# A change to a kernel

A Trainium2 kernel in Tile. Each change is traced through the code before it is run; then its result is given, and at the end why.

## The inputs

From the reference program:

~~~python
D_MODEL = 1024
BATCH = 1
SEQ = 1024
DEPTH = 1
GLA_HEADS = 4
GLA_DK = D_MODEL // 2 // GLA_HEADS
GLA_DV = D_MODEL // GLA_HEADS
GLA_RANK = 16
GLA_GATE_NORM = 16.0
GDN_HEADS = 8
GDN_DK = D_MODEL // GDN_HEADS
GDN_DV = D_MODEL // GDN_HEADS
CONV_K = 4
CHUNK = 64
D_FF = 4 * D_MODEL
EPS = 1e-6
GLA_QK = GLA_HEADS * GLA_DK
GLA_V = GLA_HEADS * GLA_DV
GDN_QK = GDN_HEADS * GDN_DK
GDN_V = GDN_HEADS * GDN_DV
GDN_CONV_DIM = 2 * GDN_QK + GDN_V
IN_WIDTHS = (GLA_QK, GLA_QK, GLA_V, GLA_V, GLA_RANK,
             GDN_CONV_DIM, GDN_V, GDN_HEADS, GDN_HEADS,
             D_MODEL, D_MODEL)
IN_DIM = 2 * GLA_QK + 2 * GLA_V + GLA_RANK + GDN_CONV_DIM + GDN_V + 2 * GDN_HEADS + 2 * D_MODEL
kernel_name = 'hybrid_gla_gdn_gated_merge_block'
_drawn_inputs = setup_inputs
def setup_inputs(seed: int = 0) -> dict:
    key = jax.random.key(seed)
    ks = jax.random.split(key, 24)
    L, D = DEPTH, D_MODEL
    f32 = jnp.float32
    def nrm(k, shape, scale):
        return jax.random.normal(k, shape, f32) * scale
    def gain(k, n):
        return 1.0 + 0.02 * jax.random.normal(k, (L, n), f32)
    dt = jnp.exp(jax.random.uniform(ks[13], (L, GDN_HEADS), f32, np.log(1e-3), np.log(1e-1)))
    return {
        'x': jax.random.normal(ks[0], (BATCH, SEQ, D), f32),
        'c': jax.random.normal(ks[1], (BATCH, D), f32),
        'ada_w': nrm(ks[2], (L, D, 6 * D), D ** -0.5),
        'ada_b': nrm(ks[3], (L, 6 * D), 0.02),
        'pre_mix_w': gain(ks[4], D),
        'post_mix_w': gain(ks[5], D),
        'pre_mlp_w': gain(ks[6], D),
        'post_mlp_w': gain(ks[7], D),
        'w_in': nrm(ks[8], (L, D, IN_DIM), D ** -0.5),
        'gla_w_lr': nrm(ks[9], (L, GLA_RANK, GLA_QK), GLA_RANK ** -0.5),
        'gla_b_lr': nrm(ks[10], (L, GLA_QK), 0.1),
        'gla_onorm_w': gain(ks[11], GLA_DV),
        'gdn_conv_w': nrm(ks[12], (L, CONV_K, GDN_CONV_DIM), CONV_K ** -0.5),
        'gdn_a_log': jnp.log(jax.random.uniform(ks[14], (L, GDN_HEADS), f32, 1.0, 16.0)),
        'gdn_dt_bias': dt + jnp.log(-jnp.expm1(-dt)),
        'gdn_onorm_w': gain(ks[15], GDN_DV),
        'w_branch_gla': nrm(ks[16], (L, GLA_V, D), GLA_V ** -0.5),
        'w_branch_gdn': nrm(ks[17], (L, GDN_V, D), GDN_V ** -0.5),
        'w_out': nrm(ks[18], (L, D, D), D ** -0.5),
        'mlp_w1': nrm(ks[19], (L, D, D_FF), D ** -0.5),
        'mlp_w2': nrm(ks[20], (L, D_FF, D), D_FF ** -0.5),
    }
def setup_inputs(seed=0):
    import zlib
    import numpy as np
    out = dict(_drawn_inputs(seed))
    spreads = {}
    factors = {'pre_mix_w': 3.241,
     'post_mix_w': 4.996,
     'pre_mlp_w': 19.06,
     'post_mlp_w': 24.034,
     'gla_onorm_w': 31.208,
     'gdn_onorm_w': 32.409,
     'gla_b_lr': 3.012}
    for name, (base, spread) in spreads.items():
        noise = np.random.default_rng([zlib.crc32(name.encode()), seed]).standard_normal(out[name].shape)
        drawn = base * np.exp(spread * noise) if base else spread * noise
        out[name] = __import__('jax').numpy.asarray(drawn.astype(out[name].dtype))
    for name, factor in factors.items():
        out[name] = (out[name] * factor).astype(out[name].dtype)
    return out
~~~

## The kernel

This version passes the check below. Parts that the changes do not touch are left out, as marked.

~~~python
from contextlib import ExitStack, nullcontext
import concourse.bass as bass
import concourse.tile as tile
from concourse import mybir
from concourse.masks import make_identity
from concourse._compat import with_exitstack
F32 = mybir.dt.float32
F32R = mybir.dt.float32r
I32 = mybir.dt.int32
U32 = mybir.dt.uint32
AF = mybir.ActivationFunctionType
ALU = mybir.AluOpType
# ... lines 13 to 21 left out
class InOrder:
    def __init__(self, tc, engine):
        self.tc, self.engine, self.strict, self.last, self.recent = tc, engine, False, None, None
    def __getattr__(self, name):
        fn = getattr(self.engine, name)
# ... lines 27 to 37 left out
def block_kernel(ctx: ExitStack, tc: tile.TileContext, x, c, ada_w, ada_b, pre_mix_w, post_mix_w,
                 pre_mlp_w, post_mlp_w, w_in, gla_w_lr, gla_b_lr, gla_onorm_w, gdn_conv_w, gdn_a_log,
                 gdn_dt_bias, gdn_onorm_w, w_branch_gla, w_branch_gdn, w_out, mlp_w1, mlp_w2, out, dbg=None):
# ... lines 41 to 43 left out
    w_out, mlp_w1, mlp_w2, out = w_out[0], mlp_w1[0], mlp_w2[0], out[0]
    cp = ctx.enter_context(tc.tile_pool(name="cp", bufs=1))
    sm = ctx.enter_context(tc.tile_pool(name="sm", bufs=3))
    w4 = ctx.enter_context(tc.tile_pool(name="w4", bufs=1))
# ... lines 48 to 51 left out
    V, A, G, T = engines = [InOrder(tc, e) for e in (nc.vector, nc.scalar, nc.gpsimd, nc.tensor)]
# ... lines 53 to 58 left out
    def t4(shape=(128, 1024), dt=F32, p="t", tag="w4"):
        return w4.tile(list(shape), dt, tag=tag, name=nm(p), bufs=tag_bufs[tag])
    def pmt():
        return pm.tile([128, 1024], F32, tag="pm", name=nm("pm"))
    def pat(shape=(128, 512)):
        return pa.tile(list(shape), F32, tag="pa", name=nm("pa"))
# ... lines 65 to 91 left out
        A.activation(t, ps, AF.Tanh, scale=0.5)
# ... lines 93 to 96 left out
        A.activation(dst, src, AF.Tanh, scale=0.5)
# ... lines 98 to 118 left out
    ident = cp.tile([128, 128], F32, name="ident")
# ... lines 120 to 154 left out
        for kp in range(4):
# ... lines 156 to 173 left out
        A.activation(xT[i], xs[i], AF.Square, accum_out=ssq[:, i:i + 1])
# ... lines 175 to 227 left out
        for _ in range(n):
            T.transpose(ap, ident, ident)
    cols, ps, ps2 = pat(), pmt(), pmt()
# ... lines 231 to 265 left out
    ps, ps2 = pmt(), pmt()
# ... lines 267 to 292 left out
    def at(dt, fn):
        agenda.append((clock[0] + dt, len(agenda) + uid[0] * 100000, fn))
        agenda.sort(key=lambda e: e[:2])
        uid[0] += 1
    def run_due():
        while agenda and agenda[0][0] <= clock[0]:
            fn = agenda.pop(0)[2]
# ... lines 300 to 377 left out
        ps = pmt()
# ... lines 379 to 383 left out
        for _ in range(n):
# ... lines 385 to 441 left out
        for hf in range(2):
# ... lines 443 to 523 left out
                V.tensor_copy(dst, z["ps"][:, i * 64:(i + 1) * 64])
            dump("beta", beta)
            dump("gc", gc)
        for t, fn in ((3, g3), (4, g4), (5, g5), (6, g6), (8, g8), (9, g9), (10, g10), (12, g12), (13, g13),
                      (24, lambda: G.dma_start(decB, dec_d.partition_broadcast(128)))):
# ... lines 529 to 539 left out
        for t, fn in ((32, lr_high), (40, lr_low), (48, wlr_split)):
# ... lines 541 to 549 left out
        A.activation(y, ps, AF.Copy, scale=ccol[:, 3 * 24 + 8 + h:3 * 24 + 8 + h + 1])
# ... lines 551 to 570 left out
    def token_sums(sq, dst, dt, add=0.0):
# ... lines 572 to 592 left out
        G.affine_select(out=r3(Dk[h]), in_=r3(Dk[h]), compare_op=ALU.is_ge, fill=-1e30, base=0,
                        pattern=[[0, 8], [1, 128]], channel_multiplier=-1)
    def key_head(h, k, on, tr, sq, ex, gram, times_):
# ... lines 596 to 600 left out
        def squares(hf):
            if not hf:
                z["tok"] = t4(p="ktok")
            pt = z.pop(hf)
# ... lines 605 to 632 left out
        for hf in range(2):
# ... lines 634 to 653 left out
        ps = pat()
# ... lines 655 to 731 left out
    def gdn_head(h, then=None):
        begin = clock[0]
        def on(t, fn):
            at(begin + t - clock[0], fn)
# ... lines 736 to 766 left out
        def conv_silu(ps, ct, t, late=0):
# ... lines 768 to 788 left out
        def att(hf):
            if not hf:
                z["att"] = t4(p="attT")
            pt = pat()
            for i in range(4):
                sl = slice((hf * 4 + i) * 128, (hf * 4 + i + 1) * 128)
# ... lines 795 to 832 left out
        def c0(t):
            sl = slice(t * 128, (t + 1) * 128)
# ... lines 835 to 847 left out
        def c2(t):
            sl = slice(t * 128, (t + 1) * 128)
# ... lines 850 to 879 left out
        def scale():
            V.tensor_tensor(r3(c["ob"]), r3(c["ob"]), colb(c["rf"], 8), ALU.mult)
        def fin(hf):
            pt, h_ = pat(), slice(hf * 512, (hf + 1) * 512)
# ... lines 884 to 936 left out
    def gla_head(hh):
# ... lines 938 to 953 left out
        def scores(hf):
            pt = pat()
# ... lines 956 to 975 left out
        def ktr(hf):
            pt = pat()
# ... lines 978 to 1009 left out
        def state(t):
            st, sl = c["st"], slice(t * 128, (t + 1) * 128)
# ... lines 1012 to 1021 left out
        def step(t):
            sl = slice(t * 128, (t + 1) * 128)
# ... lines 1024 to 1052 left out
        def fin(ft, g, half):
            if not half:
                c["pt"] = t4((128, 512), p="obT")
            pt = c["pt"]
# ... lines 1057 to 1064 left out
        def fin_pe(ft, g):
            pt, s_ = pat(), sg[ft][:, g * 512:(g + 1) * 512]
# ... lines 1067 to 1079 left out
    def branch_gate():
        for j, ps in enumerate(dense_n(8, h_rhs)):
            s_ = t4(p="sig")
            A.activation(s_, ps, AF.Tanh, scale=0.5)
# ... lines 1084 to 1086 left out
    ADA = ((2048, 16, 72, None), (3072, 24, None, sh2), (4096, 32, None, am2), (5120, 40, 80, None))
    adat = {}
    def ada_rest(n):
        i, k = divmod(n, 8)
        raw = t4(p="araw", tag="sl")
# ... lines 1092 to 1103 left out
    def ada_total(i):
        _, b0, w0, dst = ADA[i]
# ... lines 1106 to 1112 left out
        def total():
            z["ps"] = pat()
            T.matmul(z["ps"][:, 0:32], quad.rearrange("p a b -> p (a b)"), r, start=True, stop=True)
        def columns():
            o = small(8, "gcol", 1) if dst is None else dst
            for c in range(4):
                q = slice(32 * c, 32 * c + 32)
                V.tensor_tensor(o[q], z["ps"][q, 0:32].rearrange("p (t c) -> p c t", c=4)[:, c], bias[q], ALU.add)
            if dst is None:
                V.tensor_tensor(o, o, vcol[:, w0:w0 + 8], ALU.mult)
                at(10, lambda: ada_row(i, o))
            elif dst is am2:
# ... lines 1125 to 1129 left out
    def ada_row(i, g):
        ps, row = pat(), sm.tile([128, 256], F32, tag="gst", name=nm("grow"), bufs=3)[:, 0:128]
        T.transpose(ps[0:8, 0:128], g, ident)
# ... lines 1133 to 1138 left out
        G.affine_select(out=causal, in_=causal, compare_op=ALU.is_ge, fill=0.0, base=0,
                        pattern=[[1, 128]], channel_multiplier=-1)
# ... lines 1141 to 1146 left out
    def on(t, fn):
        at(begin + t - clock[0], fn)
# ... lines 1149 to 1155 left out
    for h, ps in enumerate(dense_n(6, h_rhs), 2):
# ... lines 1157 to 1175 left out
    for j, _ in enumerate(branch_gate()):
# ... lines 1177 to 1193 left out
    sub, add, mul = ALU.subtract, ALU.add, ALU.mult
    HALF = (slice(0, 512), slice(512, 1024))
    FULL = slice(0, 1024)
    def tt(E, o, a, b, op):
        return E.tensor_tensor(o, a, b, op)
    def pair_tile(p, tag="w4", dt=F32):
        return t4((128, 2, 512), dt, p, tag)
# ... lines 1201 to 1203 left out
    def st(t, fn):
        at(stage0[0] + t - clock[0], fn)
    z_ = [[None] * 4 for _ in range(2)]
    class Branch:
# ... lines 1208 to 1210 left out
        def load_x(self, key, tag="w4"):
            ka, tb = key
            self.x[key] = []
            for kp in range(2):
                t = pair_tile("xq", tag)
                DMA.dma_start(t, self.o_d[2 * ka + kp][:, :, HALF[tb]].rearrange("f p q -> p f q"))
# ... lines 1217 to 1221 left out
        def load_w(self, key, ring=False):
            if ring:
                r_ = rp.tile([128, 4, 512], F32, tag="raw", name=nm("raw"))
                ka, cb = key
                DMA.dma_start(r_, self.w[ka * 512:(ka + 1) * 512, HALF[cb]].rearrange("(k p) c -> p k c", p=128))
                self.q[key] = [r_[:, :, h * 256:(h + 1) * 256] for h in range(2)]
            else:
                self.q[key] = [t4((128, 4, 256), p="wq") for _ in range(2)]
                for h in range(2):
                    DMA.dma_start(self.q[key][h], self.src(key, h))
        def add_w(self, key, other):
            for h in range(2):
                G.dma_start(self.q[key][h], self.src(other, h), accum_op=ALU.add)
# ... lines 1235 to 1238 left out
        def x_cast(self, p, key, kp):
            o = self.xo[p, kp] = [pair_tile("oH", dt=F32R), pair_tile("oL", dt=F32R)]
            A.copy(o[0], self.x[key][kp])
        def x_low(self, p, key, kp):
            H, L = self.xo[p, kp]
            tt(V, L, self.x[key][kp], H.bitcast(F32), sub)
        def w_cast(self, p, key, h):
            o = self.wo[p, h] = [t4((128, 4, 256), F32R, "wB", "wt") for _ in range(2)]
            A.copy(o[0], self.q[key][h])
        def w_low(self, p, key, h):
            H, L = self.wo[p, h]
            tt(V, L, self.q[key][h], H.bitcast(F32), sub)
        def x_t2(self, kp):
            t = self.x.setdefault("t2", [None, None])
            t[kp] = pair_tile("xq")
            tt(V, t[kp], self.x[Q22][kp], self.x[Q12][kp], sub)
        def w_neg(self, p, key, h):
            H, L = self.wo[p, h]
            A.activation(L, H.bitcast(F32), AF.Copy, scale=-1.0)
            G.dma_start(L, self.src(key, h), accum_op=ALU.add)
        def load_s(self, cb, tb, h):
            s_ = self.s[cb, tb, h] = pair_tile("sl", "sl")
            DMA.dma_start(s_, sig_d[self.i][2 * cb + h][:, :, HALF[tb]].rearrange("f p q -> p f q"))
        def product(self, p, ps, start):
            for j in range(4):
                for k in range(4):
# ... lines 1265 to 1267 left out
                    o = ps[j // 2][:, HALF[j % 2]]
# ... lines 1269 to 1273 left out
    def r2(ps):
        return ps.rearrange("p (a b) -> p a b", a=2)
# ... lines 1276 to 1282 left out
    def rows_of(r, gated=True):
        for kp in range(2):
            r += [(25 + kp, "x_sum", Q21, Q21, "t2", kp),
                  (26 + kp, "x_cast", "P4", Q21, kp), (27 + kp, "x_low", "P4", Q21, kp),
                  (33 + kp, "x_cast", "P5", Q12, kp), (34 + kp, "x_low", "P5", Q12, kp),
                  (41 + kp, "x_cast", "P3", Q22, kp), (42 + kp, "x_low", "P3", Q22, kp)]
        for h in range(2):
            r += [(32 + 2 * h, "w_cast", "P5", A21, h), (36 + 2 * h, "w_low", "P5", A21, h),
                  (38 + 4 * h, "w_cast", "P3", A12, h), (44 + 3 * h, "w_low", "P3", A12, h)]
# ... lines 1292 to 1294 left out
        return sorted(r, key=lambda e: e[0])
    def split_raw(r, p, key, c0, c1, dma=True, lag=2):
        for h, c_ in ((0, c0), (1, c1)):
            r += [(c_, "w_cast", p, key, h), (c_ + (1 if dma else lag), "w_neg" if dma else "w_low", p, key, h)]
    def gla_plan():
# ... lines 1300 to 1302 left out
        split_raw(r, "P2", A12, -10, -7)
        split_raw(r, "P1", A11, -3, 1)
        split_raw(r, "P4", A22, 22, 25, False, 4)
        for kp in range(2):
            r += [(-6 + kp, "x_cast", "P2", Q21, kp), (-5 + kp, "x_low", "P2", Q21, kp),
                  (-1 + kp, "x_cast", "P1", Q11, kp), (kp, "x_low", "P1", Q11, kp),
                  (1 + kp, "x_sum", Q12, Q12, Q11, kp), (3 + kp, "x_t2", kp), (5 + kp, "x_sum", Q11, "t2", Q11, kp),
                  (8 + kp, "x_cast", "P6", "t2", kp), (9 + kp, "x_low", "P6", "t2", kp),
                  (8 + 2 * kp, "w_sum", A11, A21, A11, kp), (10 + kp, "w_cast", "P6", A11, kp), (12 + kp, "w_low", "P6", A11, kp),
                  (14 + kp, "w_sum", A12, A12, A11, kp), (15 + kp, "w_sum", A11, A22, A11, kp),
                  (17 + kp, "x_cast", "P7", Q11, kp), (18 + kp, "x_low", "P7", Q11, kp),
                  (19 + kp, "w_cast", "P7", A11, kp), (20 + kp, "w_low", "P7", A11, kp)]
        return rows_of(r)
    def next_plan(gated):
        r = [(-28, "load_w", A11, True), (-26, "load_x", Q12), (-24, "load_x", Q11), (-20, "load_w", A12), (-17, "load_x", Q21),
             (-18, "load_w", A21), (-12, "load_x", Q22), (-10, "add_w", A21, A22), (-7, "load_w", A22, True)]
        split_raw(r, "P2", A12, -11, -7)
        split_raw(r, "P1", A11, -3, 1)
        split_raw(r, "P4", A22, 21, 25, False)
        for kp in range(2):
            r += [(-18 + kp, "x_sum", Q12, Q12, Q11, kp),
                  (-7 + kp, "x_cast", "P2", Q21, kp), (-6 + kp, "x_low", "P2", Q21, kp),
                  (-4 + 2 * kp, "x_t2", kp),
                  (1 + kp, "x_cast", "P1", Q11, kp), (2 + kp, "x_low", "P1", Q11, kp),
                  (4 + kp, "w_sum", A11, A21, A11, kp), (6 + kp, "x_sum", Q11, "t2", Q11, kp),
                  (9 + kp, "x_cast", "P6", "t2", kp), (10 + kp, "x_low", "P6", "t2", kp),
                  (18 + kp, "x_cast", "P7", Q11, kp), (19 + kp, "x_low", "P7", Q11, kp),
                  (9 + kp, "w_cast", "P6", A11, kp), (12 + 2 * kp, "w_low", "P6", A11, kp),
                  (15 + kp, "w_sum", A12, A12, A11, kp), (18 + kp, "w_sum", A11, A22, A11, kp),
                  (19 + kp, "w_cast", "P7", A11, kp), (21 + 2 * kp, "w_low", "P7", A11, kp)]
# ... lines 1333 to 1335 left out
    def gla_read(p, ps, h):
        pv, u = r2(ps[h]), ga.u
        if p in ("P2", "P6", "P7"):
            y = u[p, h] = pair_tile("U", "hd" if p == "P2" else "w4")
            A.copy(y, pv)
            return
        cb, tb = {"P1": (0, 0), "P4": (1, 0), "P5": (1, 1), "P3": (0, 1)}[p]
        s_ = ga.s.pop((cb, tb, h))
        if p == "P4":
            y = pair_tile("z")
            V.scalar_tensor_tensor(y, s_, 1.0, pv, add, mul)
        else:
            y = u[{"P1": "P2", "P5": "P7", "P3": "P6"}[p], h]
            tt(V, y, pv, y, add)
            V.scalar_tensor_tensor(y, s_, 1.0, y, add, mul)
        z_[tb][2 * cb + h] = y
    def md_read(p, ps, h):
        pv, u = r2(ps[h]), md.u
        if p in ("P2", "P6", "P7"):
            y = u[p, h] = pair_tile("U", {"P2": "hd", "P6": "sl", "P7": "w4"}[p])
            A.copy(y, pv)
            return
        cb, tb = {"P1": (0, 0), "P4": (1, 0), "P5": (1, 1), "P3": (0, 1)}[p]
        if p == "P4":
            y = pair_tile("U", "hd")
            A.activation(y, pv, AF.Tanh, scale=0.5)
        else:
            y = u.pop(({"P1": "P2", "P5": "P7", "P3": "P6"}[p], h))
            tt(V, y, pv, y, add)
            at(1, lambda: A.activation(y, y, AF.Tanh, scale=0.5))
        at(3, lambda: DMA.dma_start(sig_d[1][2 * cb + h][:, :, HALF[tb]].rearrange("f p q -> p f q"), y))
    def z_add(tb, kp, y):
        tt(V, zf(tb, kp), zf(tb, kp), y, add)
    def gdn_read(p, ps, h):
        pv, u = r2(ps[h]), gd.u
        if p in ("P2", "P6", "P7"):
            y = u[p, h] = pair_tile("U", "hd" if p == "P2" else "w4")
            A.copy(y, pv)
        elif p == "P1":
            y = u["P2", h]
            tt(V, y, pv, y, add)
            V.scalar_tensor_tensor(y, gd.s.pop((0, 0, h)), 1.0, y, add, mul)
            at(9 - 2 * h, lambda: z_add(0, h, y))
        elif p == "P4":
            s_ = gd.s.pop((1, 0, h))
            V.scalar_tensor_tensor(s_, s_, 1.0, pv, add, mul)
            z_add(0, 2 + h, s_)
        else:
            cb = int(p == "P5")
            y = u["P7" if cb else "P6", h]
            tt(V, y, pv, y, add)
            V.scalar_tensor_tensor(y, gd.s.pop((cb, 1, h)), 1.0, y, add, mul)
            z_add(1, 2 * cb + h, y)
            for i in range(2):
                dump("mT", zf(1, 2 * cb + h)[:, i], lambda t, i=i: t[(4 * cb + 2 * h + i) * 128:(4 * cb + 2 * h + i + 1) * 128, HALF[1]])
    def branch(b, read):
        ps = None
        for p in ORDER:
            start = p in ("P2", "P1", "P5")
            if start:
                ps = [pmt(), pmt()]
# ... lines 1397 to 1399 left out
    wx, ww, bq = {}, {}, {}
    B11, B12, B21, B22 = (0, 0), (0, 1), (1, 0), (1, 1)
    def wo_ring(kp):
        raw = rp.tile([128, 2, 1024], F32, tag="raw", name=nm("raw"))
        DMA.dma_start(raw, w_out[kp * 256:(kp + 1) * 256, :].rearrange("(k p) c -> p k c", p=128))
        bq[B11, kp], bq[B12, kp] = raw[:, :, HALF[0]], raw[:, :, HALF[1]]
    def wo_quad(key, kp, tag):
        t = bq[key, kp] = pair_tile("wq", tag)
        DMA.dma_start(t, w_out[512 + kp * 256:768 + kp * 256, HALF[key[1]]].rearrange("(k p) c -> p k c", p=128))
    def b_sum(o, a, b, kp):
        if (o, kp) not in bq:
            bq[o, kp] = pair_tile("wq")
        tt(V, bq[o, kp], bq[a, kp], bq[b, kp], sub)
    sumx = [None, None]
    def aq(key, kp):
        return sumx[kp] if key == "s1" else z_[key[0]][2 * key[1] + kp]
    def a_sum(o, a, b, kp, op=sub):
        if o == "s1":
            sumx[kp] = pair_tile("xq")
        tt(V, aq(o, kp), aq(a, kp), aq(b, kp), op)
    def a_cast(p, key, kp):
        wx[p, kp] = [pair_tile("mH", dt=F32R), pair_tile("mL", dt=F32R)]
        A.copy(wx[p, kp][0], aq(key, kp))
    def a_low(p, key, kp):
        tt(V, wx[p, kp][1], aq(key, kp), wx[p, kp][0].bitcast(F32), sub)
# ... lines 1425 to 1430 stand in the diff
    def out_plan():
# ... lines 1432 to 1447 stand in the diff
                  (25 + kp, b_cast, "P3", B22, kp), (26 + kp, b_low, "P3", B22, kp),
# ... lines 1449 to 1455 stand in the diff
        for j in range(4):
            c_ = slice(j * 128, j * 128 + 128)
            for k in range(4):
                (xH, xL), (wH, wL) = wx[p, k // 2], ww[p, k // 2]
                mmc(ps[j], xH[:, k % 2, c_], wH[:, k % 2], start and k == 0, False, not start)
                mmc(ps[j], xH[:, k % 2, c_], wL[:, k % 2], False, False, not start)
                mmc(ps[j], xL[:, k % 2, c_], wH[:, k % 2], False, k == 3, not start)
                if k % 2:
                    tick()
# ... lines 1465 to 1476 left out
    ORDER = ("P2", "P1", "P6", "P7", "P4", "P5", "P3")
# ... lines 1478 to 1480 left out
    gw1 = t4(p="gw1", tag="hd")
    st(G0 + 52, lambda: DMA.dma_start(gw1, gw_d[0].partition_broadcast(128)))
# ... lines 1483 to 1486 left out
    F = [[None] * 4 for _ in range(2)]
    ops = {}
    def split_op(key, src, kps=(0, 1), tag="w4"):
        for kp in kps:
            H, L = ops[key, kp] = [pair_tile("o" + key, tag, F32R) for _ in range(2)]
            A.copy(H, src[kp])
            tt(V, L, src[kp], H.bitcast(F32), sub)
    va, vb = [small(8, "va") for _ in range(2)], [small(4, "vb") for _ in range(2)]
    Y, xrs, xhs = {}, {}, {}
    def load_x(t):
        xrs[t] = t4(p="xr", tag="sl" if t % 4 < 2 else "w4")
        LD.dma_start(xrs[t], x[t * 128:(t + 1) * 128, :])
    def square(hf, c, j, src):
        if c == 0 and hf == 0:
            out_ = Y["jk"][:, j % 2]
        else:
            if 4 * hf + j not in xhs:
                xhs[4 * hf + j] = t4(p="xh")
            out_ = xhs[4 * hf + j][:, HALF[c]]
# ... lines 1506 to 1512 stand in the diff
        tt(V, v, va[hf][:, a:a + n], va[hf][:, 4 + a:4 + a + n], add)
        V.tensor_scalar(v, v, 1.0 / D, 4 * EPS, ALU.mult, ALU.add)
        rn[hf, a] = rsqrt(v, n)
    def residual(hf, j, a):
        xr, r_ = xrs[4 * hf + j], rn[hf, a][:, j - a:j - a + 1]
        for c in range(2):
            V.scalar_tensor_tensor(xr[:, HALF[c]], Y[hf, c, j // 2][:, j % 2], r_, xr[:, HALF[c]], mul, add)
        dump("x1", xr, lambda y: y[(4 * hf + j) * 128:(4 * hf + j + 1) * 128, :])
        at(2, lambda: LD.dma_start(out[(4 * hf + j) * 128:(4 * hf + j + 1) * 128, :], xr))
    def square2(hf, j):
        A.activation(xhs[4 * hf + j], xrs[4 * hf + j], AF.Square, accum_out=vb[hf][:, j:j + 1])
    def norm2(hf, a, n):
        v = small(n, "cw")
        V.tensor_scalar(v, vb[hf][:, a:a + n], 1.0 / D, EPS, ALU.mult, ALU.add)
        r_ = rsqrt(v, n)
# ... lines 1528 to 1543 stand in the diff
    y_d = [dr.tile([7, 128, 2, 512], F32, name=f"y_d{c}") for c in range(NC_)]
    u_d = [dr.tile([128, 512], F32, name=f"u_d{g}") for g in range(NG)]
    def prod1(ps, w, key, first):
        for k in range(4):
            H, L = ops[key, k // 2]
            wh, wl, xh, xl = w[:, 0, k], w[:, 1, k], H[:, k % 2], L[:, k % 2]
            mmc(ps, wh, xh, first and k == 0, False, not first)
            mmc(ps, wh, xl, False, False, not first)
            mmc(ps, wl, xh, False, k == 3, not first)
            if k % 2:
                tick()
    def w_high(src):
        w = t4((128, 2, 4, 128), F32R, "w1", "wt")
        A.copy(w[:, 0], src)
# ... lines 1558 to 1563 left out
            ring.append(rp.tile([128, 2, 8, 128], F32, tag="raw", name=nm("raw")))
        raw1[g] = ring[g % 4 // 2][:, g % 2]
        LD.dma_start(raw1[g], mlp_w1[:, g * 256:g * 256 + 128].rearrange("(k p) c -> p k c", p=128))
    w1 = {}
    def prep_pass1(g, k, dt):
        src = raw1[g][:, 4 * k:4 * k + 4, :]
        def high():
            w1[g, k] = w_high(src)
        at(dt, high)
        at(dt + 1, lambda: w_low(w1[g, k], src))
# ... lines 1574 to 1599 stand in the diff
        on(t, lambda a=a: square2(0, a))
# ... lines 1601 to 1643 stand in the diff
            ops[key, kp] = [pair_tile("o" + key, tag, F32R) for _ in range(2)]
            A.copy(ops[key, kp][0], src[kp])
        def low(key, src, kp):
            H, L = ops[key, kp]
            tt(V, L, src[kp], H.bitcast(F32), sub)
        def steps(key, o, a, b, tag="w4"):
            if a:
                yield lambda: tt(V, o[0], a[0], b[0], sub)
                yield lambda: (tt(V, o[1], a[1], b[1], sub), cast(key, o, 0, tag))
            else:
                yield lambda: cast(key, o, 0, tag)
            yield lambda: (low(key, o, 0), cast(key, o, 1, tag))
            yield lambda: low(key, o, 1)
        for s_ in (("B22", b22, None, None, "hd"), ("T1", b12, b12, b11), ("T2", b12, b22, b12), ("T3", b11, b12, b11),
                   ("T4", b21, b21, b12)):
            yield from steps(*s_)
    todo = []
    def some(n):
        for _ in range(min(n, len(todo))):
            todo.pop(0)()
# ... lines 1664 to 1671 left out
    def prep_pass2(g):
# ... lines 1673 to 1678 left out
        return [lambda: tt(V, q[1, 0], q[1, 0], q[1, 1], add),
                lambda: (tt(V, q[0, 0], q[1, 0], q[0, 0], sub), high("P5", q[1, 0])),
                lambda: (high("P6", q[0, 0]), low("P5", q[1, 0])),
                lambda: (low("P6", q[0, 0]), tt(V, q[1, 0], q[1, 1], q[0, 0], sub)),
                lambda: (high("P7", q[1, 0]), tt(V, q[0, 1], q[0, 1], q[0, 0], sub), high("P4", q[1, 1])),
                lambda: (low("P7", q[1, 0]), high("P3", q[0, 1])),
                lambda: low("P4", q[1, 1]),
                lambda: low("P3", q[0, 1])]
    uys = {}
    def load_uy(g):
# ... lines 1689 to 1695 stand in the diff
        at(2, lambda: LD.dma_start(dst, src))
    for n, (g, k) in enumerate(PASS1):
        if n + 2 < len(PASS1):
            prep_pass1(*PASS1[n + 2], 0)
        if n % 2 and n // 2 + 4 < NG:
            at(0, lambda n=n: load_pass1(n // 2 + 4))
        if n == 22:
            load_pass2(0, [t4((128, 4, 256), p="raw", tag="sl") for _ in range(2)])
        elif n in (27, 30):
# ... lines 1705 to 1709 left out
        if n == 30:
            p1 = prep_pass2(1)
            for j in range(4):
                at(j, p1.pop(0))
        if n < 30:
            at(0, lambda: some(1))
            if n % 2:
                at(1, lambda: some(1))
        if n == len(PASS1) - 1:
# ... lines 1719 to 1725 stand in the diff
        else:
            prod1(acc1[g], w1.pop((g, 1)), "B21", False)
            A.activation(uy1[g][:, 1], acc1.pop(g), AF.Relu)
            A.activation(uy1[g][:, 1], uy1[g][:, 1], AF.Square)
            store(y_d[g // 2][0, :, g % 2, :], uy1.pop(g)[:, 1])
    BANK = {"P6": "b", "P5": "c", "P3": "c", "P7": "d", "P4": "d"}
    OPS1 = {"P6": "T2", "P7": "T3", "P5": "T1", "P4": "T4", "P3": "B22"}
    state = {}
    def banks_of(g):
        s_ = state[g] = {}
        p = [pat() for _ in range(3)] if g % 2 else [pmt()]
        if g % 2:
            s_["b"], s_["c"], s_["d"] = p
        else:
            q_ = pmt()
            s_["b"], s_["c"], s_["d"] = p[0][:, HALF[0]], p[0][:, HALF[1]], q_[:, HALF[0]]
        s_["y2"], s_["yx"] = pair_tile("y2"), pair_tile("yx")
        s_["uy"] = uys.pop(g)
# ... lines 1744 to 1746 left out
    def done(g, key):
        s_ = state[g]
        u2, y11 = s_["uy"][:, 0], s_["uy"][:, 1]
        y21, y22, y12 = s_["y2"][:, 0], s_["y2"][:, 1], s_["yx"][:, 0]
        if key == "P6":
            tt(V, u2, s_["b"], u2, add)
        elif key == "P7":
            tt(V, y22, s_["d"], u2, add)
        elif key == "P5":
            tt(V, y22, s_["c"], y22, add)
            relu2(y22)
        elif key == "P4":
# ... lines 1759 to 1763 left out
    def sums_y(g):
        s_ = state[g]
        c, e = g // 2, g % 2
        y11 = s_["uy"][:, 1]
# ... lines 1768 to 1772 left out
        sa, sb = pair_tile("sa"), pair_tile("sb")
# ... lines 1774 to 1779 left out
    def product1(g, key):
        s_ = state[g]
        prod1(s_[BANK[key]], w2p.pop((g, key)), OPS1[key], key not in ("P3", "P4"))
        at(0, lambda: done(g, key))
    GROUPS = ((0,), (1, 2), (3, 4), (5, 6))
    ORD = ("P1", "P2", "P5", "P3", "P6", "P7", "P4")
    SLOT = {"P1": 0, "P2": 1, "P4": 2, "P5": 3, "P6": 4, "P7": 5, "P3": 6}
    seq = [(gi, key, c) for gi, grp in enumerate(GROUPS) for key in ORD for c in grp]
    yo, wop, wb = {}, {}, {}
    def load_w2(c, top):
        if top:
            r_ = rp.tile([128, 2, 1024], F32, tag="raw", name=nm("raw"))
            LD.dma_start(r_, mlp_w2[c * 512:(c + 1) * 512, :].rearrange("(g a p) d -> a p g d", g=2, a=2)[0])
            wb[c, "11"], wb[c, "12"] = r_[:, :, HALF[0]], r_[:, :, HALF[1]]
        else:
            for j, h_ in enumerate(HALF):
                b_ = wb[c, f"2{j + 1}"] = pair_tile("wb")
                LD.dma_start(b_, mlp_w2[c * 512:(c + 1) * 512, h_].rearrange("(g a p) d -> a p g d", g=2, a=2)[1])
    def load_y(n):
        _, key, c = seq[n]
        H, L = yo[n] = pair_tile("yH", "w4", F32R), pair_tile("yL", "w4", F32R)
        LD.dma_start(L.bitcast(F32), y_d[c][SLOT[key]])
    def high_y(n):
        H, L = yo[n]
        A.copy(H, L.bitcast(F32))
    def low_y(n):
        H, L = yo[n]
        tt(V, L, L.bitcast(F32), H.bitcast(F32), sub)
    WSRC = {"P1": "11", "P2": "21", "P5": "12", "P3": "22", "P6": "12", "P7": "11", "P4": "21"}
    def sum_w(n):
        _, key, c = seq[n]
        o, a, b = {"P5": ("12", "12", "11"), "P6": ("12", "22", "12"), "P7": ("11", "12", "11"),
                   "P4": ("21", "21", "12")}.get(key, (None,) * 3)
        if o:
            tt(V, wb[c, o], wb[c, a], wb[c, b], sub)
    def high_w(n):
        _, key, c = seq[n]
        H, L = wop[n] = pair_tile("w2", "wt", F32R), pair_tile("w2", "wt", F32R)
        A.copy(H, wb[c, WSRC[key]])
    def low_w(n):
        _, key, c = seq[n]
        H, L = wop[n]
        tt(V, L, wb[c, WSRC[key]], H.bitcast(F32), sub)
    def stage(n, offs, fn):
        if n + offs < len(seq):
            fn(n + offs)
# ... lines 1826 to 1842 left out
    some(len(todo))
    banks_of(0)
    ahead2 = p1
    product1(0, "P6")
    for g in range(NG):
# ... lines 1848 to 1859 left out
        product1(g, "P7")
        product1(g, "P5")
        if g + 1 < NG:
            banks_of(g + 1)
            product1(g + 1, "P6")
        product1(g, "P4")
        product1(g, "P3")
        for j, fn in enumerate(sums_y(g)):
            at(3 + j, fn)
    gw2 = [None]
    big = [pmt(), pmt()]
    yacc = [t4(p="ya") for _ in range(NT)]
    pend = {}
    def read(gi, key, i, ps):
        a_, h_ = {"P2": (i, 0), "P5": (4 + i, 1), "P3": (i, 1), "P6": (i, 1), "P7": (4 + i, 1), "P4": (4 + i, 0)}[key]
        dst = yacc[a_][:, HALF[h_]]
        if gi == 0 and key in ("P2", "P5", "P3", "P4"):
            A.copy(dst, ps)
        else:
            tt(V, dst, ps, dst, add)
    def read1(i):
        a_ = big[i // 2][:, HALF[i % 2]].unsqueeze(1).to_broadcast([128, 2, 512])
# ... lines 1882 to 1885 left out
    def last_ops():
        c = NC_ - 1
        def yb(s0):
            H, L = yo["e", s0] = pair_tile("yH", "w4", F32R), pair_tile("yL", "w4", F32R)
            LD.dma_start(L.bitcast(F32), y_d[c][s0])
# ... lines 1891 to 1894 left out
        def wh(key, tag):
            H, L = wop["e", key] = pair_tile("w2", tag, F32R), pair_tile("w2", tag, F32R)
            A.copy(H, wb[c, key])
        def wl(key):
            H, L = wop["e", key]
            tt(V, L, wb[c, key], H.bitcast(F32), sub)
        def gate():
            gw2[0] = t4(p="gw2", tag="sl")
# ... lines 1903 to 1910 left out
    for gi, grp in enumerate(GROUPS[1:]):
        n = seq.index((gi + 1, "P1", grp[0]))
# ... lines 1913 to 1915 left out
    for n, dt, fn in last_ops():
        due.setdefault(len(seq) + n, []).append((dt, fn))
    for n in range(len(seq)):
        gi, key, c = seq[n]
        grp = GROUPS[gi]
        first, end = c == grp[0], c == grp[-1]
        for dt, fn in due.get(n, ()):
            at(dt, fn)
        at(0, lambda n=n: stage(n, LOADY, load_y))
        at(0, lambda n=n: stage(n, 2, high_y))
        at(1, lambda n=n: stage(n, 2, low_y))
        at(1, lambda n=n: stage(n, 2, high_w))
        at(2, lambda n=n: stage(n, 2, low_w))
        at(3, lambda n=n: stage(n, 3, sum_w))
        for i in range(4):
            if key == "P1":
                ps = big[i // 2][:, HALF[i % 2]]
                start, cont = gi == 0 and first, gi > 0
            else:
                if first and key in ("P2", "P5", "P6"):
                    banks[i] = pat()
                ps = banks[i]
                start, cont = first and key in ("P2", "P5", "P6"), key not in ("P2", "P5", "P6")
            part(ps, yo[n], wop[n], i, start, end, cont)
            if end and key != "P1":
                at(1, lambda gi=gi, key=key, i=i, ps=ps: read(gi, key, i, ps))
            if end and key == "P1" and gi == len(GROUPS) - 1:
# ... lines 1943 to 1946 left out
    def finish(t, ps):
# ... lines 1948 to 1953 left out
        for i, c_ in enumerate(parts):
            tt(V, ya[:, c_], ps[i] if end else ps, ya[:, c_], add)
            A.activation(jk[:, c_], ya[:, c_], AF.Square, accum_out=v2[:, i:i + 1])
            tt(V, yg[:, c_], ya[:, c_], gw2[0][:, c_], mul)
# ... lines 1958 to 1964 left out
        if not end:
            A.activation(yg, yg, AF.Copy, scale=r)
            G.dma_start(out[rows, :], yg, accum_op=add)
            return
        for i, c_ in enumerate(HALF):
            V.scalar_tensor_tensor(xr[:, c_], yg[:, c_], r, xr[:, c_], ALU.mult, ALU.add)
            (ST if i else LD).dma_start(out[rows, c_], xr[:, c_])
    ENDS = (HALF[0], slice(512, 768), slice(768, 1024))
    YS = {(0, 0): 0, (0, 1): 1, (1, 0): 3, (1, 1): 2}
    flush()
    for t in range(NT):
        hf, to = t // 4, slice(t % 4 * 128, t % 4 * 128 + 128)
        end = t == NT - 1
        ps = [pat() for _ in ENDS] if end else pmt()
        for i, cs in enumerate(ENDS if end else (None,)):
            for a_ in range(2):
                H, L = yo["e", YS[hf, a_]]
                for f in range(2):
                    for (lh, w_) in ((H, 0), (H, 1), (L, 0)):
                        for cf in ((cs.start // 512,) if end else (0, 1)):
                            w = wop["e", f"{a_ + 1}{cf + 1}"][w_]
                            o_, w = (ps[i], w[:, f, cs.start % 512:(cs.stop - 1) % 512 + 1]) if end else (ps[:, HALF[cf]], w[:, f])
                            T.matmul(o_[:, :cs.stop - cs.start] if end else o_, lh[:, f, to], w,
                                     start=(a_ == 0 and f == 0 and w_ == 0 and lh is H), stop=(a_ == 1 and f == 1 and lh is L))
# ... lines 1989 to 1991 left out
_INS = ['x', 'c', 'ada_w', 'ada_b', 'pre_mix_w', 'post_mix_w', 'pre_mlp_w', 'post_mlp_w', 'w_in', 'gla_w_lr',
        'gla_b_lr', 'gla_onorm_w', 'gdn_conv_w', 'gdn_a_log', 'gdn_dt_bias', 'gdn_onorm_w', 'w_branch_gla',
        'w_branch_gdn', 'w_out', 'mlp_w1', 'mlp_w2']
# ... lines 1995 to 2014 left out
~~~

## The check

Each version is built for the chip and then run in the instruction-level simulator with its race detector on. The run must end, and the outputs must be finite and agree with the reference within bounds. A version can fail by a data race, a semaphore race, a deadlock, NaN or inf, wrong values, a read of memory that it has not written, or a refusal by the build. The simulator fills memory that was never written with NaN and refuses most reads of bytes that still belong to an earlier tile. Tile gives a tile its slot at its first write; tiles of one tag take their slots in the order in which the code first writes them, while other ready work may be reordered; a deadlock over slots is found when the kernel is built. The race detector takes semaphore waits and drains, with what follows from them, as order. Queue order serves between TensorE's matmuls and transposes, except in the row-tile case below; on another engine it does not order a compute instruction's write after an earlier compute instruction's read, whatever the distance. It also counts as data races, when nothing orders them, two engines on one PSUM bank and 32-partition quadrant, reads included; two matmuls from different row tiles of one tiling mode into one bank and quadrant; and two Pool instructions in which different Q7 cores both read or both write the same 16 partitions, the cores being counted from each operand's start partition. A wait on an engine's compute instruction covers its earlier compute instructions. Most reads of SBUF or PSUM bytes last written under another tensor's name are refused, padding included.

## Change 1, to the kernel above

~~~diff
--- before.py
+++ after.py
@@ -1425,6 +1425,11 @@
     def b_cast(p, key, kp):
         ww[p, kp] = [pair_tile("wO", "wt", F32R) for _ in range(2)]
         A.copy(ww[p, kp][0], bq[key, kp])
+    def b_neg(p, key, kp):
+        H, L = ww[p, kp]
+        A.activation(L, H.bitcast(F32), AF.Copy, scale=-1.0)
+        r0 = key[0] * 512 + kp * 256
+        G.dma_start(L, w_out[r0:r0 + 256, HALF[key[1]]].rearrange("(k p) c -> p k c", p=128), accum_op=ALU.add)
     def b_low(p, key, kp):
         tt(V, ww[p, kp][1], bq[key, kp], ww[p, kp][0].bitcast(F32), sub)
     Z11, Z12, Z21, Z22 = (0, 0), (0, 1), (1, 0), (1, 1)
@@ -1432,16 +1437,16 @@
         r = [(-27, wo_ring, 0), (-24, wo_ring, 1)]
         for kp in range(2):
             r += [(-21 + kp, wo_quad, B21, kp, "hd"), (-13 + kp, wo_quad, B22, kp, "w4"),
-                  (-11 + 4 * kp, b_cast, "P2", B21, kp), (-10 + 4 * kp, b_low, "P2", B21, kp),
+                  (-11 + 4 * kp, b_cast, "P2", B21, kp), (-10 + 4 * kp, b_neg, "P2", B21, kp),
                   (-10 + kp, a_cast, "P2", Z12, kp), (-9 + kp, a_low, "P2", Z12, kp),
-                  (-3 + 4 * kp, b_cast, "P1", B11, kp), (-2 + 4 * kp, b_low, "P1", B11, kp),
+                  (-3 + 4 * kp, b_cast, "P1", B11, kp), (-2 + 4 * kp, b_neg, "P1", B11, kp),
                   (-4 + kp, a_cast, "P1", Z11, kp), (-3 + kp, a_low, "P1", Z11, kp),
                   (4 + kp, b_sum, B11, B12, B11, kp), (6 + kp, b_sum, "t2", B22, B11, kp),
                   (1 + 3 * kp, a_sum, "s1", Z21, Z22, kp, add), (2 + 3 * kp, a_sum, Z11, "s1", Z11, kp),
                   (6 + kp, a_cast, "P6", Z11, kp), (8 + kp, a_low, "P6", Z11, kp),
                   (9 + kp, b_cast, "P6", "t2", kp), (10 + kp, b_low, "P6", "t2", kp),
-                  (12 + kp, a_sum, Z12, Z12, Z11, kp), (14 + kp, a_sum, Z21, Z22, Z11, kp),
-                  (14 + kp, a_cast, "P5", "s1", kp), (16 + kp, a_low, "P5", "s1", kp),
+                  (15 + kp, a_sum, Z12, Z12, Z11, kp), (19 + kp, a_sum, Z21, Z22, Z11, kp),
+                  (13 + kp, a_cast, "P5", "s1", kp), (17 + kp, a_low, "P5", "s1", kp),
                   (17 + kp, b_cast, "P5", B11, kp), (18 + kp, b_low, "P5", B11, kp),
                   (20 + kp, b_sum, B12, B22, B12, kp), (22 + kp, b_sum, B21, B21, "t2", kp),
                   (20 + kp, a_cast, "P3", Z12, kp), (21 + kp, a_low, "P3", Z12, kp),
@@ -1449,7 +1454,7 @@
                   (24 + kp, a_cast, "P7", Z21, kp), (25 + kp, a_low, "P7", Z21, kp),
                   (29 + kp, a_cast, "P4", Z22, kp), (30 + kp, a_low, "P4", Z22, kp),
                   (33 + kp, b_cast, "P7", B12, kp), (34 + kp, b_low, "P7", B12, kp),
-                  (41 + kp, b_cast, "P4", B21, kp), (42 + kp, b_low, "P4", B21, kp)]
+                  (41 + kp, b_cast, "P4", B21, kp), (41 + 4 * kp, b_low, "P4", B21, kp)]
         for t, fn, *a in sorted(r, key=lambda e: e[0]):
             st(G0 + 56 + t, lambda fn=fn, a=a: fn(*a))
     def out_product(p, ps, start):
@@ -1506,7 +1511,7 @@
         A.activation(out_, src, AF.Square, accum_out=va[hf][:, 4 * c + j:4 * c + j + 1])
     def weigh(hf, c, h):
         y = Y[hf, c, h]
-        tt(G, y, y, gw1[:, HALF[c]].unsqueeze(1).to_broadcast([128, 2, 512]), mul)
+        tt(V, y, y, gw1[:, HALF[c]].unsqueeze(1).to_broadcast([128, 2, 512]), mul)
     rn = {}
     def norm1(hf, a, n):
         v = small(n, "cv")
@@ -1528,16 +1533,16 @@
         for j in range(a, a + n):
             V.tensor_scalar(xhs[4 * hf + j], xrs.pop(4 * hf + j), r_[:, j - a:j - a + 1], None, ALU.mult)
     def turn(hf, a, g):
-        pt = pmt()
-        for i in range(4):
+        pt = pat()
+        for i in range(2):
             for e in range(2):
                 T.transpose(pt[:, i * 256 + e * 128:i * 256 + e * 128 + 128],
-                            xhs[4 * hf + a + e][:, (4 * g + i) * 128:(4 * g + i + 1) * 128], ident)
-        for i in range(4):
-            k = 4 * g + i
-            if F[hf][k // 2] is None:
-                F[hf][k // 2] = pair_tile("F")
-            A.activation(F[hf][k // 2][:, k % 2, a * 128:(a + 2) * 128], pt[:, i * 256:(i + 1) * 256], AF.Identity,
+                            xhs[4 * hf + a + e][:, (2 * g + i) * 128:(2 * g + i + 1) * 128], ident)
+        if F[hf][g] is None:
+            F[hf][g] = pair_tile("F")
+        for i in range(2):
+            k = 2 * g + i
+            A.activation(F[hf][g][:, i, a * 128:(a + 2) * 128], pt[:, i * 256:(i + 1) * 256], AF.Identity,
                          scale=am2[:, k:k + 1], bias=sh2[:, k:k + 1])
     NG = 16
     NC_ = 8
@@ -1574,26 +1579,29 @@
     base = clock[0]
     def on(t, fn):
         at(base + t - clock[0], fn)
-    def four(ps):
-        return [ps[j // 2][:, HALF[j % 2]] for j in range(4)]
-    def copy_y(key, ps):
+    def copy_y(key, h, ps):
         y = Y[key] = pair_tile("y")
+        for e in range(2):
+            A.copy(y[:, e], ps[2 * h + e])
+    def copy_first(h, ps):
+        y = Y[0, 0, h] = pair_tile("y")
         A.copy(y, r2(ps))
-    def add_y(key, j, ps):
-        y = Y[key][:, j % 2]
+    def first_half(j, ps):
+        y = Y[0, 0, j // 2][:, j % 2]
         tt(V, y, ps, y, add)
-    def first_half(h, ps):
-        tt(V, Y[0, 0, h], r2(ps), Y[0, 0, h], add)
     def second_half(j, ps):
         square(0, 1, j, ps)
         if j % 2 == 0:
             Y[0, 1, j // 2] = pair_tile("y", "hd")
         tt(V, Y[0, 1, j // 2][:, j % 2], ps, gw1[:, HALF[1]], mul)
+    def add_y(c, h, ps):
+        y = Y[1, c, h]
+        tt(V, y, r2(ps), y, add)
     for t, n in ((6, 0), (8, 1), (26, 2), (28, 3), (48, 4), (50, 5), (55, 6), (57, 7)):
         on(t, lambda n=n: load_x(n))
     for h in range(2):
         on(14 + 4 * h, lambda h=h: (Y.__setitem__("jk", pair_tile("jk")), [square(0, 0, 2 * h + e, Y[0, 0, h][:, e]) for e in range(2)]))
-        on(16 + 4 * h, lambda h=h: weigh(0, 0, h))
+        on(26 + 2 * h, lambda h=h: weigh(0, 0, h))
     for a, t in ((0, 38), (2, 42)):
         on(t, lambda a=a: (norm1(0, a, 2), residual(0, a, a), residual(0, a + 1, a)))
     for a, t in ((0, 40), (2, 45)):
@@ -1601,43 +1609,44 @@
         on(t + 1, lambda a=a: square2(0, a + 1))
     for a, t in ((0, 42), (2, 47)):
         on(t, lambda a=a: norm2(0, a, 2))
-    for a, t in ((0, 45), (2, 51)):
-        for g in range(2):
-            on(t + g, lambda a=a, g=g: turn(0, a, g))
+    for a, t in ((0, 49), (2, 53)):
+        for g in range(4):
+            on(t + g // 2, lambda a=a, g=g: turn(0, a, g))
     for kp in range(2):
-        on(53 + kp, lambda kp=kp: split_op("B11", F[0][0:2], (kp,)))
-        on(56 + kp, lambda kp=kp: split_op("B21", F[0][2:4], (kp,)))
+        on(55 + kp, lambda kp=kp: split_op("B11", F[0][0:2], (kp,)))
+        on(58 + kp, lambda kp=kp: split_op("B21", F[0][2:4], (kp,)))
         on(38 + 2 * kp, lambda kp=kp: (load_pass1(2 * kp), load_pass1(2 * kp + 1)))
     on(49, lambda: prep_pass1(0, 0, 0))
     on(51, lambda: prep_pass1(1, 0, 0))
     for n, (c, h) in enumerate(((1, 0), (1, 1), (0, 0), (0, 1))):
         on((56, 57, 59, 60)[n], lambda c=c, h=h: [square(1, c, 2 * h + e, Y[1, c, h][:, e]) for e in range(2)])
         on((57, 58, 60, 61)[n], lambda c=c, h=h: weigh(1, c, h))
-    on(64, lambda: norm1(1, 0, 4))
+    on(66, lambda: norm1(1, 0, 4))
     for j in range(4):
-        on(64 + j, lambda j=j: residual(1, j, 0))
-        on(66 + j, lambda j=j: square2(1, j))
-    on(71, lambda: norm2(1, 0, 4))
-    for n in range(4):
-        on(74 + n, lambda n=n: turn(1, n // 2 * 2, n % 2))
-    psb, psc = None, None
+        on(67 + 2 * j, lambda j=j: residual(1, j, 0))
+        on(69 + 2 * j, lambda j=j: square2(1, j))
+    on(77, lambda: norm2(1, 0, 4))
+    for n in range(8):
+        on(79 + n // 2, lambda n=n: turn(1, n // 4 * 2, n % 4))
+    psa, psb, psc = [pmt(), pmt()], None, None
     for p in ("P2", "P1", "P6", "P5", "P3", "P7", "P4"):
-        if p in ("P2", "P1"):
-            psb = [pmt(), pmt()]
+        if p == "P1":
+            psb = [pat() for _ in range(4)]
         elif p == "P7":
-            psc = [pat() for _ in range(4)]
+            psc = [pmt(), pmt()]
         for h in range(2):
-            if p == "P1":
-                at(5 + 4 * h, lambda h=h, ps=psb: first_half(h, ps[h]))
-            elif p in ("P2", "P6", "P5"):
-                key = {"P2": (0, 0, h), "P6": (1, 0, h), "P5": (1, 1, h)}[p]
-                at(5 + 4 * h, lambda h=h, ps=psb, key=key: copy_y(key, ps[h]))
+            if p == "P2":
+                at(5 + 4 * h, lambda h=h: copy_first(h, psa[h]))
+            elif p in ("P6", "P5"):
+                at(5 + 4 * h, lambda h=h, c=int(p == "P5"): copy_y((1, c, h), h, psb))
+            elif p in ("P7", "P4"):
+                at(5 + 4 * h, lambda h=h, c=int(p == "P7"): add_y(c, h, psc[h]))
         for j in range(4):
-            if p == "P3":
-                at(3 + 2 * j, lambda j=j, ps=psb: second_half(j, four(ps)[j]))
-            elif p in ("P7", "P4"):
-                at(3 + 2 * j, lambda j=j, ps=psc, c=int(p == "P7"): add_y((1, c, j // 2), j, ps[j]))
-        out_product(p, psc if p in ("P7", "P4") else four(psb), p in ("P2", "P1", "P7"))
+            if p in ("P1", "P3"):
+                at(3 + 2 * j, lambda j=j, fn=first_half if p == "P1" else second_half: fn(j, psb[j]))
+        two = psa if p == "P2" else psc
+        out_product(p, psb if p in ("P1", "P6", "P5", "P3") else [two[j // 2][:, HALF[j % 2]] for j in range(4)],
+                    p in ("P2", "P1", "P7"))
     def t_ops():
         b11, b21, b12, b22 = [F[hf][2 * kh:2 * kh + 2] for hf in range(2) for kh in range(2)]
         def cast(key, src, kp, tag="w4"):
@@ -1689,7 +1698,7 @@
         uy = uys[g] = pair_tile("uy")
         LD.dma_start(uy[:, 0], u_d[g])
         LD.dma_start(uy[:, 1], y_d[g // 2][0, :, g % 2, :])
-    at(23, lambda: todo.extend(t_ops()))
+    at(27, lambda: todo.extend(t_ops()))
     PASS1 = [(0, 0)] + [e for g in range(NG - 1) for e in ((g + 1, 0), (g, 1))] + [(NG - 1, 1)]
     acc1, uy1 = {}, {}
     def store(dst, src):
@@ -1719,7 +1728,7 @@
             load_uy(0)
         if k == 0:
             acc1[g] = pat()
-            uy1[g] = pair_tile("uy", "sl" if 4 <= g < 10 and g % 3 else "w4")
+            uy1[g] = pair_tile("uy", "sl" if 7 <= g < 10 and g % 3 else "w4")
             prod1(acc1[g], w1.pop((g, 0)), "B11", True)
             A.copy(uy1[g][:, 0], acc1[g])
             store(u_d[g], uy1[g][:, 0])
~~~

### Trace

1. Hunks in order.
 - `b_neg` is new: ScalarE writes L, then a Pool-queue accumulating DMA adds `w_out` rows to it (tag "wt").
 - `out_plan`: P2 and P1 weights use `b_neg`; four activation-side rows and P4's `b_low` move.
 - `weigh` goes from G to V.
 - `turn` takes a one-bank `pat()` with two k per call instead of a two-bank `pmt()` with four.
 - The readers become `copy_y`, `copy_first`, `first_half`, `second_half`, `add_y`; `four` is removed.
 - Times move for weigh, turn, split_op, norm1, residual, square2 and norm2.
 - The product loop uses `psa` (2 pmt), `psb` (4 pat), `psc` (2 pmt).
 - `t_ops` extends at 27 instead of 23.
 - `uy` for g=4,5 moves from "sl" to "w4".

2. `b_neg` source. For B21=(1,0), r0 = 512 + kp*256 with `HALF[0]`; `wo_quad` loads `w_out[512 + kp * 256:768 + kp * 256, HALF[key[1]]]`, the same rows. For B11=(0,0), r0 = kp*256, and `wo_ring` loads `kp * 256:(kp+1)*256` with `[:, :, HALF[0]]`. Both use "(k p) c -> p k c" and give [128,2,512], the shape of L. The new L is -H + w, the value `b_low` made. B11 is altered in place by `b_sum` only at 4 and 5, and `b_neg` reads DRAM anyway, so no altered value enters.

3. Legality and order of `b_neg`. The Trainium skill's DMA page allows accumulate and cast only on the GpSimd path and says an accumulating DMA must not overlap another access to its bytes. The DMA is on G. L is written by one activation before it, and the matmul reads after it; these are ordinary tile accesses of one tile, which Tile orders with semaphores. Each destination element is named once. H comes from `b_cast`, written one tick earlier: P2 at -11 and -7, with negs at -10 and -6; P1 at -3 and 1, with negs at -2 and 2. P1's product begins at 8. No unwritten read.

4. P4's rows: could `b_low` run before `b_cast` for kp=0, both now at 41? In `r`, `b_cast` precedes `b_low` within one kp, `sorted` is stable, and `at` breaks ties with the growing `uid[0] * 100000`. H is written first. For kp=1: 42, then 45. P4 starts at 48 (seven products of 4×2 ticks: P2 0, P1 8, P6 16, P5 24, P3 32, P7 40, P4 48, end 56). First-write order in "wt" is still H0, L0, H1, L1, ahead of `w1` at 49.

5. Activation sums. s1 = Z21+Z22 at 1 and 4; Z11 = s1-Z11 at 2 and 5. P6 casts Z11 at 6, 7 with lows at 8, 9, and Z11 is not changed after that. Z12 = Z12-Z11 now at 15, 16, needed at 20, 21 by P3's cast; its P2 cast was at -10. Z21 = Z22-Z11 now at 19, 20, needed at 24, 25 by P7. s1 is cast at 13, 14 with lows at 17, 18, and nothing overwrites it. P5 starts at 24. Values are unchanged.

6. PSUM content: does each product still accumulate into the right sum? Start is true for P2, P1, P7. psa gets P2. psb gets P1, +P6, +P5, +P3. psc gets P7, +P4. The old loop made new pmt at P2 and P1, kept the second through P3, and used pat for P7 and P4: the same grouping. A pmt half is 512 fp32, one bank, and each psb tile is one bank, so a `first_mm` clear (whole bank, as the PSUM page states) hits no other group.

7. Reader times, by hand. Product j ends at tick 2(j+1). P2: `copy_first` at 5 and 9, with j=0,1 done at 4 and j=2,3 at 8. P1: `first_half` at 8+3+2j = 11, 13, 15, 17. P6: `copy_y` h=0 at 21, h=1 at 25; P5 rewrites bank j=0 only after 24 and j=2 after 28. So h=1 is issued at 25 before P5's j=2, and h=0 at 21 before P5's j=0. P3's `second_half` at 35, 37, 39, 41; P5's copy for h=0 is at 29 and h=1 at 33, while P3's j=2 begins after 36. P7: `add_y` at 45 and 49, P4's j=2 begins after 52. P4: 53 and 57. Each bank read precedes, in code, the next write of that bank, and Tile serialises a same-bank pair on two engines.

8. Late binding. `copy_first` captures h and reads psa, set once. `copy_y` and `add_y` read psb and psc when called, each assigned once, before scheduling. `fn` is bound by default. `add_y` key (1,c,h): c=1 for P7, 0 for P4, as before; those Y exist from 21 to 33.

9. First half chain. Y[0,0,0] is complete at 13, square at 14; Y[0,0,1] at 17, square at 18. Weigh at 26 and 28, after the squares and before residual at 38 and 42. `norm1(0,0,2)` at 38 needs squares at 35, 37; `norm1(0,2,2)` at 42 needs 39, 41. On V, weigh has two SBUF inputs, both starting at partition 0, so the quadrant warning does not apply.

10. `turn`. Columns i*256+e*128+128 reach 512 exactly. k = 2g+i gives old k//2 = g, k%2 = i, for g 0..3. All four F[0] tiles are complete by 54; split B11 at 55, 56 and B21 at 58, 59. Pass 1 entry n=0 starts at 56, its second-half `ops["B11",1]` set by the tick to 56; n=2 uses B21 at 60. Both exist.

11. Bank pool use. psb's last read is at 41; the turns take pat from 49. psc takes pmt at 40, psa's last read being at 9. The later turns at 79..82 share pat with at most two live acc1 tiles. `t_ops` lists F[1] at 56+27=83, after the last turn at 82. From n=14 to 29 there are 16+8 pops for 3+4·4 = 19 steps, and `some(len(todo))` finishes any rest.

12. Second half. Y[1,1] is complete at 49, squared at 56, 57, weighed 57, 58. Y[1,0,1] is complete at 57, squared at 60, weighed at 61. norm1 at 66, residuals 67..73, square2 69..75, norm2 at 77, turn from 79. Nothing reads early.

13. Slots. Delayed residuals hold xr 4 and 5 in "sl" until 77; uy for g=4 (clock 70) and g=5 (74) therefore move to "w4". The buffer counts (`tag_bufs`) are left out, so a total cannot be formed. Y's release by V residuals needs no ScalarE op later than those uy copies, so no cycle is seen.

14. Weighing. Values, bank reads and orders close. The riskiest new access is the accumulating DMA onto L in `b_neg`, closed by its source rows matching `wo_ring` and `wo_quad` and by its tile dependencies. What remains open is slot pressure in "w4" behind unseen counts, a possible deadlock. The forecast is a pass.

Verdict before the run: it passes the check (chance of passing: 77 in 100).

### Result

The version passed the check. It also gave the right result on a Trainium2 chip.

## Why change 1 passed

A near version deadlocked:

~~~text
DeadlockException: Deadlock detected!
Tile uy3153_11378 (needed by I-11400, InstTensorCopy from kernel.py::29) is waiting for a slot of tag 'sl' of pool 'w4' (bufs=2); all of that tag's slots are held by xr3056_11068, xr3066_11101.
If the tiles on a line above must be live at the same time, raise bufs= for their tag or give some of them another tag.
  line 2020, in kernel: with _tile.TileContext(nc) as tc:
~~~

From that version to this one:

~~~diff
--- before.py
+++ after.py
@@ -1615,5 +1615,5 @@
     for kp in range(2):
         on(55 + kp, lambda kp=kp: split_op("B11", F[0][0:2], (kp,)))
-        on(56 + kp, lambda kp=kp: split_op("B21", F[0][2:4], (kp,)))
+        on(58 + kp, lambda kp=kp: split_op("B21", F[0][2:4], (kp,)))
         on(38 + 2 * kp, lambda kp=kp: (load_pass1(2 * kp), load_pass1(2 * kp + 1)))
     on(49, lambda: prep_pass1(0, 0, 0))
@@ -1729,5 +1729,5 @@
         if k == 0:
             acc1[g] = pat()
-            uy1[g] = pair_tile("uy", "sl" if 4 <= g < 10 and g % 3 else "w4")
+            uy1[g] = pair_tile("uy", "sl" if 7 <= g < 10 and g % 3 else "w4")
             prod1(acc1[g], w1.pop((g, 0)), "B11", True)
             A.copy(uy1[g][:, 0], acc1[g])
~~~

The place most easily broken is tag "sl", which the message gives two slots. `load_x` puts `xr` 4 and 5 there at 48 and 50, and their last compute read is `norm2(1, 0, 4)`, which the change moves from 71 to 77. That `norm2` reads `vb` of all four token tiles, so it needs the ScalarE `square2` of j=2 and 3, now at 73 and 75. The `uy` copy for g=4 is PASS1 entry 7: its product starts at 70 and its `A.copy` comes at 72, ahead of those squares. With `uy` in "sl", the copy waits for `xr`, `xr` waits for `norm2`, and `norm2` waits for squares written behind the copy on ScalarE, whose calls go through `InOrder`.

The near version's message shows this wait: a `uy` TensorCopy without a slot, both held by `xr` tiles. The message does not number it, but tiles of one tag are first written in code order and both holders are still `xr`, so it is the first `uy` in that tag, g=4. The other line that differs moves the B21 split, which is in "w4" and before the copy in both versions, and is no part of this wait. `7 <= g` sends g=4 and 5 to "w4"; the first `uy` still in "sl", g=7, copies at 84, after 77. Before the change, `norm2` at 71 preceded the copy at 72, which protected the old `4 <= g`. The rule, that a tile takes its slot at first write, comes from the checker's text; the holders come from the message.

The trace in hindsight. The forecast was right. Step 13 decided it: it saw `xr` 4 and 5 in "sl" until 77 and tied the move of g=4 and 5 to that. It then followed "Y's release" and not the cycle that the line prevents, through the squares at 73 and 75 that `norm2` needs. Its 70 and 74 are the product starts; the copies come at 72 and 76. Step 13 also lacked the unprinted `tag_bufs`; the pass settles step 14's doubt about slot pressure in "w4".

To carry over. When a change delays the last read of tiles in a shared tag, find the next first write in that tag and check that no instruction that read depends on is queued behind it on the same engine.
